# Starting the residual-add semaphore `x_added` at one, with all its waits shifted, and gating the per-layer gain load on it

A Trainium2 kernel in raw Bass, reviewed for correctness before it was run.

## The reference

~~~python
import math
import jax, jax.numpy as jnp
from jax import lax
import numpy as np
D_MODEL = 1024
BATCH = 1
SEQ = 1024
DEPTH = 2
CHUNK = 64
Q_BLOCK = 128
HEAD_DIM = 64
H_SB = 6
H_SW = 6
H_SW_KV = 2
SW_GROUP = H_SW // H_SW_KV
WINDOW = 128
W_CHUNKS = WINDOW // CHUNK
H_DIFF = 4
DIFF_QK_DIM = HEAD_DIM // 2
DIFF_V_DIM = HEAD_DIM
SB_W = H_SB * HEAD_DIM
SW_Q_W = H_SW * HEAD_DIM
SW_KV_W = H_SW_KV * HEAD_DIM
DF_QK_W = H_DIFF * 2 * DIFF_QK_DIM
DF_V_W = H_DIFF * DIFF_V_DIM
IN_WIDTHS = (SB_W, SB_W, SB_W, SW_Q_W, SW_KV_W, SW_KV_W, DF_QK_W, DF_QK_W, DF_V_W)
IN_WIDTH = SB_W * 3 + SW_Q_W + 2 * SW_KV_W + 2 * DF_QK_W + DF_V_W
MIX_WIDTH = SB_W + SW_Q_W + DF_V_W
D_FF = 4 * D_MODEL
NUM_BUCKETS = 32
MAX_DISTANCE = 128
N_BIAS_HEADS = H_SW + H_DIFF
EPS = 1e-6
NEG = -1e30
kernel_name = 'hybrid_stickbreak_swa_sink_diffattn_block'
def _rmsnorm(x, g):
    xf = x.astype(jnp.float32)
    y = xf * lax.rsqrt(jnp.mean(xf * xf, axis=-1, keepdims=True) + EPS)
    return (y * g.astype(jnp.float32)).astype(x.dtype)
def _t5_bucket(rel):
    half = NUM_BUCKETS // 2
    max_exact = half // 2
    ret = jnp.where(rel > 0, half, 0)
    n = jnp.abs(rel)
    nf = jnp.maximum(n, max_exact).astype(jnp.float32)
    large = max_exact + (jnp.log(nf / max_exact) / math.log(MAX_DISTANCE / max_exact)
                         * (half - max_exact)).astype(jnp.int32)
    large = jnp.minimum(large, half - 1)
    return ret + jnp.where(n < max_exact, n, large)
def _to_heads(t, h, d):
    b, s, _ = t.shape
    return t.reshape(b, s, h, d).transpose(0, 2, 1, 3)
def _stick_breaking(q, k, v):
    b, s, _ = q.shape
    nb = s // Q_BLOCK
    q = _to_heads(q, H_SB, HEAD_DIM)
    k = _to_heads(k, H_SB, HEAD_DIM)
    v = _to_heads(v, H_SB, HEAD_DIM)
    qb = q.reshape(b, H_SB, nb, Q_BLOCK, HEAD_DIM).transpose(2, 0, 1, 3, 4)
    starts = jnp.arange(nb, dtype=jnp.int32) * Q_BLOCK
    key_pos = jnp.arange(s, dtype=jnp.int32)
    scale = HEAD_DIM ** -0.5
    def block(args):
        q_blk, start = args
        z = jnp.einsum('bhqd,bhkd->bhqk', q_blk, k).astype(jnp.float32) * scale
        t = start + jnp.arange(Q_BLOCK, dtype=jnp.int32)
        valid = key_pos[None, :] < t[:, None]
        log_stay = jnp.where(valid, jax.nn.log_sigmoid(-z), 0.0)
        after = lax.cumsum(log_stay, axis=3, reverse=True) - log_stay
        w = jnp.where(valid, jnp.exp(jax.nn.log_sigmoid(z) + after), 0.0)
        return jnp.einsum('bhqk,bhkd->bhqd', w.astype(v.dtype), v)
    out = lax.map(block, (qb, starts))
    return out.transpose(1, 0, 3, 2, 4).reshape(b, s, SB_W)
def _sliding_window(q, k, v, sink, rel_bias):
    b, s, _ = q.shape
    nc = s // CHUNK
    band = W_CHUNKS * CHUNK
    q = q.reshape(b, nc, CHUNK, H_SW_KV, SW_GROUP, HEAD_DIM).transpose(0, 3, 4, 1, 2, 5)
    def band_kv(t):
        t = t.reshape(b, nc, CHUNK, H_SW_KV, HEAD_DIM).transpose(0, 3, 1, 2, 4)
        tp = jnp.pad(t, ((0, 0), (0, 0), (W_CHUNKS - 1, 0), (0, 0), (0, 0)))
        return jnp.concatenate([tp[:, :, w:w + nc] for w in range(W_CHUNKS)], axis=3)
    kb = band_kv(k)
    vb = band_kv(v)
    i = jnp.arange(CHUNK, dtype=jnp.int32)[:, None]
    j = jnp.arange(band, dtype=jnp.int32)[None, :]
    rel = j - (W_CHUNKS - 1) * CHUNK - i
    bias = rel_bias[_t5_bucket(rel)][..., :H_SW].astype(jnp.float32)
    bias = bias.transpose(2, 0, 1).reshape(H_SW_KV, SW_GROUP, CHUNK, band)[None, :, :, None]
    c = jnp.arange(nc, dtype=jnp.int32)[:, None, None]
    valid = (c - (W_CHUNKS - 1) + j[None] // CHUNK) >= 0
    sc = jnp.einsum('bhgcid,bhcjd->bhgcij', q, kb).astype(jnp.float32) * (HEAD_DIM ** -0.5) + bias
    sc = jnp.where(valid, sc, NEG)
    sink_b = sink.astype(jnp.float32).reshape(1, H_SW_KV, SW_GROUP, 1, 1, 1)
    m = jnp.maximum(sc.max(axis=-1, keepdims=True), sink_b)
    p = jnp.exp(sc - m)
    p = p / (p.sum(axis=-1, keepdims=True) + jnp.exp(sink_b - m))
    o = jnp.einsum('bhgcij,bhcjd->bhgcid', p.astype(v.dtype), vb)
    return o.transpose(0, 3, 4, 1, 2, 5).reshape(b, s, SW_Q_W)
def _diff_attention(q, k, v, lam_p, gain, lam_init, rel_bias):
    b, s, _ = q.shape
    nb = s // Q_BLOCK
    q = q.reshape(b, s, H_DIFF, 2, DIFF_QK_DIM).transpose(0, 2, 3, 1, 4)
    k = k.reshape(b, s, H_DIFF, 2, DIFF_QK_DIM).transpose(0, 2, 3, 1, 4)
    v = _to_heads(v, H_DIFF, DIFF_V_DIM)
    lp = lam_p.astype(jnp.float32)
    lam = jnp.exp(jnp.sum(lp[0] * lp[1])) - jnp.exp(jnp.sum(lp[2] * lp[3])) + lam_init
    qb = q.reshape(b, H_DIFF, 2, nb, Q_BLOCK, DIFF_QK_DIM).transpose(3, 0, 1, 2, 4, 5)
    starts = jnp.arange(nb, dtype=jnp.int32) * Q_BLOCK
    key_pos = jnp.arange(s, dtype=jnp.int32)
    scale = DIFF_QK_DIM ** -0.5
    def block(args):
        q_blk, start = args
        t = start + jnp.arange(Q_BLOCK, dtype=jnp.int32)
        rel = key_pos[None, :] - t[:, None]
        bias = rel_bias[_t5_bucket(rel)][..., H_SW:].astype(jnp.float32).transpose(2, 0, 1)
        sc = jnp.einsum('bhmqd,bhmkd->bhmqk', q_blk, k).astype(jnp.float32) * scale + bias[None, :, None]
        valid = (key_pos[None, :] // CHUNK) <= (t[:, None] // CHUNK)
        p = jax.nn.softmax(jnp.where(valid, sc, NEG), axis=-1)
        a = p[:, :, 0] - lam * p[:, :, 1]
        return jnp.einsum('bhqk,bhkd->bhqd', a.astype(v.dtype), v)
    o = lax.map(block, (qb, starts))
    o = o.transpose(1, 0, 3, 2, 4).reshape(b, s, H_DIFF, DIFF_V_DIM)
    o = _rmsnorm(o, gain) * (1.0 - lam_init)
    return o.reshape(b, s, DF_V_W)
def setup_inputs(seed: int = 0) -> dict:
    key = jax.random.key(seed)
    ks = jax.random.split(key, 12)
    f32 = jnp.float32
    x = jax.random.normal(ks[0], (BATCH, SEQ, D_MODEL), f32)
    rel_bias = 0.5 * jax.random.normal(ks[1], (NUM_BUCKETS, N_BIAS_HEADS), f32)
    norm1_g = 1.0 + 0.02 * jax.random.normal(ks[2], (DEPTH, D_MODEL), f32)
    w_in = jax.random.normal(ks[3], (DEPTH, D_MODEL, IN_WIDTH), f32) * D_MODEL ** -0.5
    sw_sink = 0.5 * jax.random.normal(ks[4], (DEPTH, H_SW), f32)
    diff_lambda = 0.1 * jax.random.normal(ks[5], (DEPTH, 4, DIFF_QK_DIM), f32)
    diff_norm_g = 1.0 + 0.02 * jax.random.normal(ks[6], (DEPTH, DIFF_V_DIM), f32)
    w_out = jax.random.normal(ks[7], (DEPTH, MIX_WIDTH, D_MODEL), f32) * MIX_WIDTH ** -0.5
    norm2_g = 1.0 + 0.02 * jax.random.normal(ks[8], (DEPTH, D_MODEL), f32)
    w_up = jax.random.normal(ks[9], (DEPTH, D_MODEL, D_FF), f32) * D_MODEL ** -0.5
    w_down = jax.random.normal(ks[10], (DEPTH, D_FF, D_MODEL), f32) * D_FF ** -0.5
    final_g = 1.0 + 0.02 * jax.random.normal(ks[11], (D_MODEL,), f32)
    return {'x': x, 'rel_bias': rel_bias, 'norm1_g': norm1_g, 'w_in': w_in, 'sw_sink': sw_sink,
            'diff_lambda': diff_lambda, 'diff_norm_g': diff_norm_g, 'w_out': w_out,
            'norm2_g': norm2_g, 'w_up': w_up, 'w_down': w_down, 'final_g': final_g}
def reference(x, rel_bias, norm1_g, w_in, sw_sink, diff_lambda, diff_norm_g, w_out,
              norm2_g, w_up, w_down, final_g):
    offsets = []
    acc = 0
    for wdt in IN_WIDTHS[:-1]:
        acc += wdt
        offsets.append(acc)
    for l in range(DEPTH):
        h = _rmsnorm(x, norm1_g[l])
        proj = h @ w_in[l]
        sb_q, sb_k, sb_v, sw_q, sw_k, sw_v, df_q, df_k, df_v = jnp.split(proj, offsets, axis=-1)
        lam_init = 0.8 - 0.6 * math.exp(-0.3 * l)
        mix = jnp.concatenate([
            _stick_breaking(sb_q, sb_k, sb_v),
            _sliding_window(sw_q, sw_k, sw_v, sw_sink[l], rel_bias),
            _diff_attention(df_q, df_k, df_v, diff_lambda[l], diff_norm_g[l], lam_init, rel_bias),
        ], axis=-1)
        x = x + mix @ w_out[l]
        h = _rmsnorm(x, norm2_g[l])
        x = x + jnp.square(jax.nn.relu(h @ w_up[l])) @ w_down[l]
    return _rmsnorm(x, final_g)
_drawn_inputs = setup_inputs
def setup_inputs(seed=0):
    import zlib
    import numpy as np
    out = dict(_drawn_inputs(seed))
    spreads = {}
    factors = {'norm1_g': 2.804, 'sw_sink': 64.0, 'diff_norm_g': 6.01, 'final_g': 7.99, 'norm2_g': 2.7}
    for name, (base, spread) in spreads.items():
        noise = np.random.default_rng([zlib.crc32(name.encode()), seed]).standard_normal(out[name].shape)
        drawn = base * np.exp(spread * noise) if base else spread * noise
        out[name] = __import__('jax').numpy.asarray(drawn.astype(out[name].dtype))
    for name, factor in factors.items():
        out[name] = (out[name] * factor).astype(out[name].dtype)
    return out
~~~

## The kernel before

This version passed the check below.

Parts that the change does not touch are left out, as marked.

~~~python
import concourse.bass as bass
from concourse import mybir
from contextlib import ExitStack
def trunk_program(nc, x_in, weights, norm_gains, small, rel_bias, onehot, out, spill, bias_table, bias_store):
    F32, F32R = mybir.dt.float32, mybir.dt.float32r
    ALU, ACT, AX = mybir.AluOpType, mybir.ActivationFunctionType, mybir.AxisListType
    P = 128
    SEQ, D = x_in.shape
    LAYERS = small.shape[0]
    TT = SEQ // P
    KT = D // P
    HALF = 512
    HALVES = SEQ // HALF
    HD = 64
    EPS = 1e-6
    NEG = -1e30
    LOWEST = -3.0e38
    V_UNITS, QK_UNITS = 6, 14
    PROJ_UNITS = V_UNITS + QK_UNITS
    OUT_UNITS = KT
    BLOCKS, BLOCK_TILES = 8, 4
    UNITS = PROJ_UNITS + OUT_UNITS + 2 * BLOCKS * BLOCK_TILES
    COL_UNITS = PROJ_UNITS + BLOCKS * BLOCK_TILES
    BLOCK_ORDER = [(0, 0), (0, 1), (1, 0), (1, 1), (0, 2), (0, 3), (1, 2), (1, 3)]
    SBQ, SBK, SWQ, SWK, DFQ, DFK = 0, 3, 6, 9, 10, 12
    QK_SCALES = [(0, V_UNITS, 1.0), (SBQ, 3, HD ** -0.5), (SBK, 3, 1.0), (SWQ, 3, HD ** -0.5), (SWK, 1, 1.0),
                 (DFQ, 2, (HD // 2) ** -0.5), (DFK, 2, 1.0)]
    V_SB, V_SW, V_DF = 0, 384, 512
    SW_HEADS, DF_HEADS = 6, 4
    BAND = P + HD
    BIAS_COLS = DF_HEADS * SEQ + SW_HEADS * BAND
    BIAS_CHUNKS = [(c, min(c + HALF, BIAS_COLS)) for c in range(0, BIAS_COLS, HALF)]
    REL0 = SEQ - 1
    SINK, LAMP, GAIN, LAMI = 0, 6, 134, 198
    SB_STEPS = [(p, qh, j) for p in range(3) for qh in range(HALVES) for j in range(4 * qh + 3, -1, -1)]
    NSB = 2 * len(SB_STEPS)
    SB_GROUPS = 3 * HALVES
    N_CONST = 12
    DF_STEPS = [(i, h) for i in range(TT) for h in range(DF_HEADS)]
    def at(layer, per_layer, k):
        return layer * per_layer + k
    def wait_apart(engine, *waits):
        for semaphore, value in waits:
            engine.wait_ge(semaphore, value)
            engine.sem_inc(waits_passed, 1)
    ctx = ExitStack()
    with ctx:
        def sb(name, shape, dt=F32, where=ctx):
            return where.enter_context(nc.sbuf_tensor(name, shape, dt))
        def sem(name):
            return ctx.enter_context(nc.semaphore(name))
# ... lines 52 to 82 left out
        with ExitStack() as a:
            X = sb("X", [P, TT, D], F32, a)
# ... lines 85 to 104 left out
        ps = ctx.enter_context(nc.psum_tensor("ps", [P, 8, HALF], F32))
# ... lines 106 to 127 left out
        tok_done = sem("tok_done")
        x_added = sem("x_added")
        sq_sum = sem("sq_sum")
        rms_ready = sem("rms_ready")
        rstd_ready = sem("rstd_ready")
        xn_ready = sem("xn_ready")
        tr_done = sem("tr_done")
        ht_hi = sem("ht_hi")
# ... lines 136 to 165 left out
        sw_rden = sem("sw_rden")
        sw_tr = sem("sw_tr")
        sw_pt_act = sem("sw_pt_act")
        sw_pt_dve = sem("sw_pt_dve")
        sw_pv = sem("sw_pv")
        sw_out = sem("sw_out")
        sw_otr = sem("sw_otr")
        lam_step = sem("lam_step")
        lam_exp = sem("lam_exp")
        df_s = sem("df_s")
        df_biased = sem("df_biased")
        df_negmax = sem("df_negmax")
        df_exp = sem("df_exp")
        df_fac = sem("df_fac")
        df_comb = sem("df_comb")
        df_tr = sem("df_tr")
        df_pt_act = sem("df_pt_act")
        df_pt_dve = sem("df_pt_dve")
        df_pv = sem("df_pv")
        df_osb = sem("df_osb")
        df_norm = sem("df_norm")
        df_rms_s = sem("df_rms_s")
        df_onorm = sem("df_onorm")
        df_otr = sem("df_otr")
        out_stored = sem("out_stored")
        waits_passed = sem("waits_passed")
        MIX = SB_GROUPS + TT + TT
        XADD = TT * HALVES * (1 + BLOCKS)
        HID = BLOCKS * BLOCK_TILES * HALVES
        WROW = (BLOCK_TILES - 1) * (1 + BLOCKS)
        diag = [n for n in range(NSB) if SB_STEPS[n // 2][2] >= 4 * SB_STEPS[n // 2][1]]
        with_excl = [n for n in range(NSB) if SB_STEPS[n // 2][2] > 0]
        def up_to(these, n):
            return sum(m <= n for m in these)
        def sb_cols(n):
            p, qh, j = SB_STEPS[n // 2]
            c0 = P * max(0, j - 4 * qh)
            return p, qh, j, c0
        def unit_in_block(b, m):
            return PROJ_UNITS + OUT_UNITS + b * 2 * BLOCK_TILES + m
        block = ctx.enter_context(nc.Block())
        @block.sync
        def _(sp):
            sp.dma_start(stage[0:32, 0:2, :].rearrange("p a b -> p (a b)")[:, 0:1152], onehot).then_inc(s_in, 16)
            sp.dma_start(stage[0:32, 1, 1000:1010], rel_bias).then_inc(s_in, 16)
            sp.dma_start(X[:, :, :], x_in.rearrange("(t p) d -> p t d", p=P)).then_inc(x_loaded, 16)
            sp.wait_ge(s_tab_sb, 3)
            sp.dma_start(bias_table, xn[:, :, :].rearrange("p a b -> p (a b)")[0:10, 0:1152]).then_inc(s_tab, 16)
            sp.wait_ge(s_tab, 16)
            for h in range(DF_HEADS):
                src = bass.AP(bias_table.tensor, (SW_HEADS + h) * 1152 + REL0 - (SEQ - P) - (P - 1), [[1, P], [1, SEQ]])
                sp.dma_start(turned[:, h * SEQ:(h + 1) * SEQ], src).then_inc(bias_turned, 16)
            for h in range(SW_HEADS):
                src = bass.AP(bias_table.tensor, h * 1152 + REL0 - HD - (P - 1), [[1, P], [1, BAND]])
                sp.dma_start(turned[:, DF_HEADS * SEQ + h * BAND:DF_HEADS * SEQ + (h + 1) * BAND], src)\
                    .then_inc(bias_turned, 16)
            sp.wait_ge(bias_masked, 3)
            sp.dma_start(bias_store, bias[:, :]).then_inc(bias_stored, 16)
            sp.wait_ge(bias_stored, 16)
            def load_unit(layer, n, parity):
                row = sp.snap(layer * UNITS + n)
                sp.wait_ge(lo_split, row + 1)
                sp.dma_start(stage[:, parity, :], weights[bass.ds(row, 1), :, :].rearrange("a p n -> p (a n)"))\
                    .then_inc(stage_full[parity], 16)
            with sp.Fori(0, LAYERS) as layer:
                gain_row, small_row = sp.snap(2 * layer), sp.snap(layer)
                second_gain_row = sp.snap(2 * layer + 1)
                sp.wait_ge(xn_ready, at(layer, 2 * TT, 0))
                sp.dma_start(gain[:, :], norm_gains[bass.ds(gain_row, 1), :].broadcast_to([P, D]))\
                    .then_inc(gain_loaded, 16)
                sp.dma_start(small_sb[:, :], small[bass.ds(small_row, 1), :].broadcast_to([P, 200]))\
                    .then_inc(small_loaded, 16)
                load_unit(layer, 0, 0)
                load_unit(layer, 1, 1)
                sp.wait_ge(x_loaded, 16)
                sp.wait_ge(x_added, at(layer, XADD, 0))
                sp.dma_start(spill, X[:, :, :]).then_inc(x_spilled, 16)
                wait_apart(sp, (x_spilled, 16 * layer + 16), (xn_ready, at(layer, 2 * TT, TT)))
                sp.dma_start(gain[:, :], norm_gains[bass.ds(second_gain_row, 1), :].broadcast_to([P, D]))\
                    .then_inc(gain_loaded, 16)
                sp.dma_start(bias[:, :], bias_store).then_inc(bias_loaded, 16)
                with sp.Fori(1, (PROJ_UNITS + 2) // 2) as g:
                    load_unit(layer, 2 * g, 0)
                    load_unit(layer, 2 * g + 1, 1)
                sp.wait_ge(mix_lo, at(layer, MIX, MIX))
                sp.dma_start(X[:, 0:2, :], spill[:, 0:2, :]).then_inc(x_back[0], 16)
                sp.dma_start(X[:, 2:TT, :], spill[:, 2:TT, :]).then_inc(x_back[1], 16)
                with sp.Fori((PROJ_UNITS + 2) // 2, UNITS // 2) as g:
                    load_unit(layer, 2 * g, 0)
                    load_unit(layer, 2 * g + 1, 1)
            sp.wait_ge(xn_ready, LAYERS * 2 * TT)
            sp.dma_start(gain[:, :], norm_gains[2 * LAYERS:2 * LAYERS + 1, :].broadcast_to([P, D]))\
                .then_inc(gain_loaded, 16)
            for t in range(TT):
                sp.wait_ge(xn_ready, LAYERS * 2 * TT + t + 1)
                sp.dma_start(out[t * P:(t + 1) * P, :], X[:, t, :]).then_inc(out_stored, 16)
            sp.wait_ge(out_stored, 16 * TT)
        @block.gpsimd
        def _(pool):
            pool.sem_inc(lo_split, 2)
            nc.gpsimd.memset(ident[:, :], 0.0).then_inc(s_eye, 1)
            nc.gpsimd.memset(neg_incl[:, :], -1.0).then_inc(s_eye, 1)
            nc.gpsimd.memset(neg_excl[:, :], -1.0).then_inc(s_eye, 1)
            nc.gpsimd.memset(turn, 0.0).then_inc(s_eye, 1)
            nc.gpsimd.memset(eps[:, :], EPS).then_inc(s_const, 1)
            for first, count, value in [(0, V_UNITS, 1.0)] + [(V_UNITS + a, n, s) for a, n, s in QK_SCALES[1:]]:
                nc.gpsimd.memset(scales[:, first:first + count], value).then_inc(s_const, 1)
            pool.wait_ge(s_eye, 4)
            nc.gpsimd.affine_select(out=turn, in_=turn, compare_op=ALU.not_equal, fill=1.0, base=-(P - 1),
                                    pattern=[[1, P]], channel_multiplier=1).then_inc(s_const, 1)
            nc.gpsimd.affine_select(out=ident[:, :], in_=ident[:, :], compare_op=ALU.not_equal, fill=1.0, base=0,
                                    pattern=[[-1, P]], channel_multiplier=1).then_inc(s_const, 1)
            nc.gpsimd.affine_select(out=neg_incl[:, :], in_=neg_incl[:, :], compare_op=ALU.is_ge, fill=0.0, base=0,
                                    pattern=[[-1, P]], channel_multiplier=1).then_inc(s_const, 1)
            nc.gpsimd.affine_select(out=neg_excl[:, :], in_=neg_excl[:, :], compare_op=ALU.is_gt, fill=0.0, base=0,
                                    pattern=[[1, P]], channel_multiplier=-1).then_inc(s_const, 1)
# ... lines 282 to 284 left out
            def flat(t, s):
                return t[:, s].rearrange("p k c -> p (k c)")
            def keep_earlier_keys(part):
                return nc.gpsimd.affine_select(out=part, in_=part, compare_op=ALU.is_gt, fill=0.0, base=0,
                                               pattern=[[1, P]], channel_multiplier=-1)
            with pool.Fori(0, LAYERS) as layer:
                with pool.Fori(0, PROJ_UNITS // 2) as g:
                    for s in range(2):
# ... lines 293 to 297 left out
                            wait_apart(pool, (sp_ready, at(layer, NSB, n + 1)))
                            keep_earlier_keys(sp_sb[:, n % 4, c0:c0 + P]).then_inc(sp_masked, 1)
                    for n in (2 * i - 2, 2 * i - 1):
                        if n in diag:
                            c0 = sb_cols(n)[3]
                            wait_apart(pool, (w_ready, at(layer, NSB, n + 1)))
                            keep_earlier_keys(z_sb[:, n % 6, c0:c0 + P]).then_inc(w_masked, 1)
                for m in range(OUT_UNITS):
                    hi, lo = (wrow_hi, wrow_lo) if m < BLOCK_TILES else (hid_hi, hid_lo)
                    split_lo(layer, PROJ_UNITS + m, m % 2, hi[:, m % BLOCK_TILES], lo[:, m % BLOCK_TILES])
                with pool.Fori(0, BLOCKS) as b:
                    for m, (row, k) in enumerate(BLOCK_ORDER):
                        if row:
                            split_lo(layer, unit_in_block(b, m), m % 2, wrow_hi[:, k], wrow_lo[:, k])
                        else:
                            split_lo(layer, unit_in_block(b, m), m % 2, flat(wcol_hi, k % 2), flat(wcol_lo, k % 2))
        @block.scalar
        def _(act):
            act.wait_ge(s_const, N_CONST)
            act.wait_ge(bias_mm, len(BIAS_CHUNKS))
            def split_hi(layer, n, parity, hi):
                act.wait_ge(stage_full[parity], at(layer, 8 * UNITS, 8 * (n - parity) + 16))
                nc.scalar.activation(hi, stage[:, parity, :], ACT.Copy).then_inc(hi_split, 1)
            def flat(t, s):
                return t[:, s].rearrange("p k c -> p (k c)")
            def norm_sum(layer, norm, t):
                q = 2 * TT * layer + TT * norm + t
                nc.scalar.activation(junk[:, :], X[:, t, :], ACT.Square, accum_out=ssq[:, t:t + 1]).then_inc(sq_sum, 1)
                act.wait_ge(sq_sum, q + 1)
                nc.scalar.activation(rms[:, t:t + 1], ssq[:, t:t + 1], ACT.Sqrt, bias=eps[:, :], scale=1.0 / D)\
                    .then_inc(rms_ready, 1)
            def norm_hi(layer, norm, t):
                for c in range(2):
                    bank = 4 + 2 * (t % 2) + c
                    act.wait_ge(tr_done, 4 * TT * layer + 2 * TT * norm + 2 * t + c + 1)
                    nc.scalar.activation(act_hi[:, 4 * c:4 * c + 4, t * P:(t + 1) * P],
                                         ps[:, bank, :].rearrange("p (k c) -> p k c", k=4), ACT.Copy)\
                        .then_inc(ht_hi, 1)
            with act.Fori(0, LAYERS) as layer:
                act.wait_ge(x_loaded, 16)
                act.wait_ge(x_added, at(layer, XADD, 0))
                for t in range(2):
                    norm_sum(layer, 0, t)
                split_hi(layer, 0, 0, flat(wcol_hi, 0))
                split_hi(layer, 1, 1, flat(wcol_hi, 1))
                for t in range(TT):
                    norm_hi(layer, 0, t)
                    if t + 2 < TT:
                        norm_sum(layer, 0, t + 2)
                act.wait_ge(x_spilled, 16 * layer + 16)
                def proj_step(n, s, slot, last=False):
                    U = at(layer, COL_UNITS, n)
                    if not last:
                        act.wait_ge(half_done, 2 * U + 6)
                        split_hi(layer, n + 2, s, flat(wcol_hi, s))
                    act.wait_ge(half_done, 2 * U + 5)
                    nc.scalar.activation(qk[:, bass.ds(slot, 1), 0:HALF].rearrange("p a n -> p (a n)"),
                                         ps[:, 2 * s, :], ACT.Copy, scale=scales[:, bass.ds(n, 1)])\
                        .then_inc(evac[0], 1)
                with act.Fori(0, V_UNITS // 2) as g:
                    for s in range(2):
                        proj_step(2 * g + s, s, 2 * g + s + 8)
                for kb in range(TT):
                    act.wait_ge(vt_done, at(layer, 2 * TT, 2 * kb + 1))
                    nc.scalar.activation(v[:, kb, 0:512], ps[:, 4 + 2 * (kb % 2), :], ACT.Copy).then_inc(v_even, 1)
                with act.Fori(V_UNITS // 2, PROJ_UNITS // 2 - 1) as g:
                    for s in range(2):
                        proj_step(2 * g + s, s, 2 * g + s - V_UNITS)
                for s in range(2):
                    proj_step(PROJ_UNITS - 2 + s, s, QK_UNITS - 2 + s, last=True)
                act.preload_act_table_set("natural_log_exp_and_others")
                def softplus_parts(i):
                    for s in range(2):
                        n = 2 * i + s
                        c0 = sb_cols(n)[3]
                        act.wait_ge(z_copied, at(layer, NSB, n + 1))
                        if n >= 4:
                            act.wait_ge(sp_ready, at(layer, NSB, n - 3))
                        nc.scalar.activation(e_sb[:, n % 4, c0:], z_sb[:, n % 6, c0:], ACT.Abs).then_inc(z_abs, 1)
                    for s in range(2):
                        n = 2 * i + s
# ... lines 379 to 425 left out
                        lo = 0 if i else P
                        nc.scalar.activation(sw_pt[:, 2 * b:2 * b + 2, lo:],
                                             ps[:, 4 + b, :].rearrange("p (h c) -> p h c", h=2)[:, :, lo:], ACT.Copy)\
                            .then_inc(sw_pt_act, 1)
                    act.wait_ge(sw_otr, at(layer, TT, i + 1))
                    nc.scalar.activation(act_hi[:, 3:6, i * P:(i + 1) * P],
                                         ps[:, 7, 0:384].rearrange("p (k c) -> p k c", k=3), ACT.Copy)\
                        .then_inc(mix_hi, 1)
                act.wait_ge(lam_step, at(layer, 4, 2))
                nc.scalar.activation(lam[:, 2:4], lam[:, 0:2], ACT.Exp).then_inc(lam_exp, 1)
                def df_probs(u):
                    i, h = DF_STEPS[u]
                    n = P * (i + 1)
                    act.wait_ge(df_negmax, at(layer, len(DF_STEPS), u + 1))
                    for m in range(2):
                        pr = df_p[:, u % 2, m, 0:n]
                        nc.scalar.activation(pr, pr, ACT.Exp, bias=df_stat[:, u % 2, 1, m:m + 1],
                                             accum_out=df_stat[:, u % 2, 2, m:m + 1]).then_inc(df_exp, 1)
                df_probs(0)
                for u in range(len(DF_STEPS)):
                    if u + 1 < len(DF_STEPS):
                        df_probs(u + 1)
                    i, h = DF_STEPS[u]
                    n = min(P * (i + 1), HALF)
                    act.wait_ge(df_tr, at(layer, len(DF_STEPS), u + 1))
                    if u >= 2:
                        act.wait_ge(df_pv, at(layer, len(DF_STEPS), u - 1))
                    nc.scalar.activation(df_pt[:, u % 2, 0:n], ps[:, 4, 0:n], ACT.Copy).then_inc(df_pt_act, 1)
                act.wait_ge(df_norm, at(layer, 3, 2))
                nc.scalar.activation(df_rms, df_ssq, ACT.Sqrt, bias=eps[:, :], scale=1.0 / HD)\
                    .then_inc(df_rms_s, 1)
                for i in range(TT):
                    act.wait_ge(df_otr, at(layer, TT, i + 1))
                    nc.scalar.activation(act_hi[:, 6:8, i * P:(i + 1) * P],
                                         ps[:, 4 + i % 4, 0:256].rearrange("p (k c) -> p k c", k=2), ACT.Copy)\
                        .then_inc(mix_hi, 1)
                act.wait_ge(mix_lo, at(layer, MIX, MIX))
                for m in range(OUT_UNITS):
                    split_hi(layer, PROJ_UNITS + m, m % 2, (wrow_hi if m < BLOCK_TILES else hid_hi)[:, m % BLOCK_TILES])
                for t in range(TT):
                    act.wait_ge(x_added, at(layer, XADD, 2 * t + 2))
                    norm_sum(layer, 1, t)
                for t in range(TT):
                    norm_hi(layer, 1, t)
                with act.Fori(0, BLOCKS) as b:
                    def col_unit(m, k):
                        U = at(layer, COL_UNITS, PROJ_UNITS + b * BLOCK_TILES + k)
                        act.wait_ge(half_done, 2 * U + 2)
                        split_hi(layer, unit_in_block(b, m - m % 2) + m % 2, m % 2, flat(wcol_hi, k % 2))
                    def row_unit(m, k):
                        if k < BLOCK_TILES - 1:
                            act.wait_ge(wrow_free, at(layer, WROW, b * (BLOCK_TILES - 1) + k + 1))
                        else:
                            act.wait_ge(tok_done, at(layer, XADD, 16 + 16 * b))
                        split_hi(layer, unit_in_block(b, m - m % 2) + m % 2, m % 2, wrow_hi[:, k])
                    def hidden(k):
                        U = at(layer, COL_UNITS, PROJ_UNITS + b * BLOCK_TILES + k)
                        e0 = at(layer, HID, 2 * BLOCK_TILES * b + 2 * k)
                        for half in range(2):
                            act.wait_ge(half_done, 2 * U + 5 + half)
                            act.wait_ge(relu_sq, e0 + half + 1)
                            nc.scalar.activation(xn[:, half, 0:HALF], ps[:, 2 * (k % 2) + half, :], ACT.Relu)\
                                .then_inc(evac[half], 1)
                        for half in range(2):
                            act.wait_ge(relu_sq, e0 + half + 3)
                            nc.scalar.activation(hid_hi[:, k, half * HALF:(half + 1) * HALF],
                                                 xn[:, half, HALF:2 * HALF], ACT.Copy).then_inc(hid_hi_s, 1)
                    col_unit(0, 0)
                    col_unit(1, 1)
                    row_unit(2, 0)
                    row_unit(3, 1)
                    hidden(0)
                    col_unit(4, 2)
                    hidden(1)
                    col_unit(5, 3)
                    row_unit(6, 2)
                    row_unit(7, 3)
                    hidden(2)
                    hidden(3)
            act.wait_ge(x_added, LAYERS * XADD)
            for t in range(TT):
                norm_sum(LAYERS, 0, t)
        @block.vector
        def _(dve):
            dve.sem_inc(relu_sq, 2)
            dve.sem_inc(hid_lo_s, 2)
            dve.sem_inc(evac[0], 2)
            dve.sem_inc(evac[1], 2)
            dve.wait_ge(s_const, N_CONST)
            table = xn[:, :, :].rearrange("p a b -> p (a b)")
            for c in range(3):
                dve.wait_ge(s_tab_mm, c + 1)
                nc.vector.tensor_copy(table[0:10, 384 * c:384 * (c + 1)], ps[0:10, c, 0:384]).then_inc(s_tab_sb, 1)
            for c, (first, end) in enumerate(BIAS_CHUNKS):
                dve.wait_ge(bias_mm, c + 1)
                nc.vector.tensor_copy(bias[:, first:end], ps[:, c % 8, 0:end - first]).then_inc(bias_sb, 1)
            dve.wait_ge(bias_sb, len(BIAS_CHUNKS))
            nc.vector.memset(df_bias[0:64, :, SEQ - HD:SEQ], NEG).then_inc(bias_masked, 1)
            nc.vector.memset(sw_bias[0:64, :, P:BAND], NEG).then_inc(bias_masked, 1)
            nc.vector.memset(sw_bias[64:128, :, 0:HD], NEG).then_inc(bias_masked, 1)
            def norm_apply(layer, norm, t, final=False):
                q = 2 * TT * layer + TT * norm + t
                dve.wait_ge(rms_ready, q + 1)
                nc.vector.reciprocal(rstd[:, t:t + 1], rms[:, t:t + 1]).then_inc(rstd_ready, 1)
                dve.wait_ge(rstd_ready, q + 1)
                dve.wait_ge(gain_loaded, 32 * layer + 16 * norm + 16)
                if t >= 2 and not final:
                    dve.wait_ge(tr_done, 4 * TT * layer + 2 * TT * norm + 2 * (t - 2) + 2)
                nc.vector.scalar_tensor_tensor(out=X[:, t, :] if final else xn[:, t % 2, :], in0=X[:, t, :],
                                               scalar=rstd[:, t:t + 1], in1=gain[:, :], op0=ALU.mult, op1=ALU.mult)\
                    .then_inc(xn_ready, 1)
            def norm_lo(layer, norm, t):
                for c in range(2):
                    bank = 4 + 2 * (t % 2) + c
                    dve.wait_ge(ht_hi, 4 * TT * layer + 2 * TT * norm + 2 * t + c + 1)
                    nc.vector.tensor_tensor(act_lo[:, 4 * c:4 * c + 4, t * P:(t + 1) * P],
                                            ps[:, bank, :].rearrange("p (k c) -> p k c", k=4),
                                            act_hi[:, 4 * c:4 * c + 4, t * P:(t + 1) * P], ALU.subtract)\
                        .then_inc(ht_lo, 1)
            with dve.Fori(0, LAYERS) as layer:
                for t in range(2):
                    norm_apply(layer, 0, t)
                for t in range(TT):
                    norm_lo(layer, 0, t)
                    if t + 2 < TT:
# ... lines 551 to 667 left out
                NDF = len(DF_STEPS)
# ... lines 669 to 742 left out
                def add_x(t, half, bank, done):
                    dve.wait_ge(tok_done, done)
                    cols = X[:, t, half * HALF:(half + 1) * HALF]
                    nc.vector.tensor_tensor(cols, ps[:, bank, :], cols, ALU.add).then_inc(x_added, 1)
                dve.wait_ge(x_back[0], 16 * layer + 16)
                for t in range(TT):
                    if t == 2:
                        dve.wait_ge(x_back[1], 16 * layer + 16)
                    for half in range(2):
                        add_x(t, half, 2 * (t % 2) + half, at(layer, XADD, 2 * t + half + 1))
                for t in range(2):
                    norm_apply(layer, 1, t)
# ... lines 755 to 758 left out
                with dve.Fori(0, BLOCKS) as b:
                    for k in range(BLOCK_TILES):
                        U = at(layer, COL_UNITS, PROJ_UNITS + b * BLOCK_TILES + k)
# ... lines 762 to 772 left out
                    for g in range(TT // 2):
                        for t in (2 * g, 2 * g + 1):
                            for half in range(2):
                                q = 2 * t + half
                                bank = 4 * (1 - g % 2) + 2 * (t % 2) + half
                                add_x(t, half, bank, at(layer, XADD, 16 + 16 * b + q + 1))
            for t in range(TT):
                norm_apply(LAYERS, 0, t, final=True)
        @block.tensor
        def _(pe):
            pe.sem_inc(half_done, 4)
            pe.wait_ge(s_in, 32)
            pe.wait_ge(s_const, N_CONST)
# ... lines 786 to 797 left out
            def three(dst, lhs, rhs, first, last):
                nc.tensor.matmul(dst, lhs[0], rhs[0], start=first, stop=False)
                nc.tensor.matmul(dst, lhs[0], rhs[1], start=False, stop=False)
                return nc.tensor.matmul(dst, lhs[1], rhs[0], start=False, stop=last)
            def norm_transpose(layer, norm, t):
                pe.wait_ge(xn_ready, 2 * TT * layer + TT * norm + t + 1)
                for c in range(2):
                    bank = 4 + 2 * (t % 2) + c
# ... lines 806 to 819 left out
            with pe.Fori(0, LAYERS) as layer:
# ... lines 821 to 945 left out
                NDF = len(DF_STEPS)
# ... lines 947 to 967 left out
                    for kt in range(i + 1):
                        last = nc.tensor.matmul(ps[:, 6 + i % 2, HD * h:HD * (h + 1)],
                                                df_pt[:, u % 2, kt * P:(kt + 1) * P],
                                                v[:, kt, V_DF + HD * h:V_DF + HD * (h + 1)],
                                                start=(kt == 0), stop=(kt == i))
                    last.then_inc(df_pv, 1)
                pe.wait_ge(mix_lo, at(layer, MIX, SB_GROUPS + TT))
                df_scores(0)
                for u in range(NDF):
                    i, h = DF_STEPS[u]
                    if u + 1 < NDF:
                        df_scores(u + 1)
                    pe.wait_ge(df_comb, at(layer, 2 * NDF, 2 * u + 2))
                    if u >= 1:
                        pe.wait_ge(df_pt_act, at(layer, NDF, u))
                        if u > 16:
                            pe.wait_ge(df_pt_dve, at(layer, 16, u - 16))
                    for kt in range(i + 1):
                        last = nc.tensor.transpose(ps[:, 4 + kt // 4, (kt % 4) * P:(kt % 4 + 1) * P],
                                                   df_p[:, u % 2, 0, kt * P:(kt + 1) * P], ident[:, :])
                    last.then_inc(df_tr, 1)
                    if u >= 1:
                        df_values(u - 1)
                df_values(NDF - 1)
                pe.wait_ge(df_osb, at(layer, TT, TT))
                for i in range(TT):
                    pe.wait_ge(df_onorm, at(layer, 2 * TT, TT + i + 1))
                    if i >= 4:
                        pe.wait_ge(mix_lo, at(layer, MIX, SB_GROUPS + TT + i - 3))
                    for k in range(2):
                        last = nc.tensor.transpose(
                            ps[:, 4 + i % 4, k * P:(k + 1) * P],
                            df_sq[:, 4 * i + 2 * k:4 * i + 2 * k + 2, :].rearrange("p g d -> p (g d)"), ident[:, :])
                    last.then_inc(df_otr, 1)
                pe.wait_ge(mix_lo, at(layer, MIX, MIX))
                for t in range(TT):
                    toks = slice(t * P, (t + 1) * P)
                    for half in range(2):
                        cols = slice(half * HALF, (half + 1) * HALF)
                        if t >= 2:
                            pe.wait_ge(x_added, at(layer, XADD, 2 * (t - 2) + half + 1))
                        for k in range(KT):
                            if t == 0 and half == 0:
                                pe.wait_ge(lo_split, at(layer, UNITS, PROJ_UNITS + k + 3))
                            hi, lo = (wrow_hi, wrow_lo) if k < BLOCK_TILES else (hid_hi, hid_lo)
                            kk = k % BLOCK_TILES
                            last = three(ps[:, 2 * (t % 2) + half, :], (act_hi[:, k, toks], act_lo[:, k, toks]),
                                         (hi[:, kk, cols], lo[:, kk, cols]), k == 0, k == KT - 1)
                            if t == TT - 1 and half == 1 and k < BLOCK_TILES - 1:
                                last.then_inc(wrow_free, 1)
                        last.then_inc(tok_done, 1)
                for t in range(TT):
                    norm_transpose(layer, 1, t)
                wait_apart(pe, (ht_lo, 4 * TT * layer + 4 * TT))
                with pe.Fori(0, BLOCKS) as b:
                    pe.wait_ge(x_added, at(layer, XADD, 16 + 16 * b))
                    for k in range(BLOCK_TILES):
                        m = BLOCK_ORDER.index((0, k))
                        pe.wait_ge(lo_split, at(layer, UNITS, unit_in_block(b, m) + 3))
                        column_unit(at(layer, COL_UNITS, PROJ_UNITS + BLOCK_TILES * b + k), k % 2)
                    for g in range(TT // 2):
                        if g == 1:
                            for half in range(2):
                                pe.wait_ge(evac[half], at(layer, COL_UNITS, PROJ_UNITS + BLOCK_TILES * b + 6))
                        if g >= 2:
                            pe.wait_ge(x_added, at(layer, XADD, 16 + 16 * b + 4 * (g - 1)))
                        for k in range(BLOCK_TILES):
                            m = BLOCK_ORDER.index((1, k))
                            if g == 0:
                                pe.wait_ge(lo_split, at(layer, UNITS, unit_in_block(b, m) + 3))
                                pe.wait_ge(hid_lo_s, at(layer, HID, 2 * BLOCK_TILES * b + 2 * k + 4))
                            for t in (2 * g, 2 * g + 1):
                                toks = slice(t * P, (t + 1) * P)
                                for half in range(2):
                                    cols = slice(half * HALF, (half + 1) * HALF)
                                    bank = 4 * (1 - g % 2) + 2 * (t % 2) + half
                                    last = three(ps[:, bank, :], (hid_hi[:, k, toks], hid_lo[:, k, toks]),
                                                 (wrow_hi[:, k, cols], wrow_lo[:, k, cols]),
                                                 k == 0, k == BLOCK_TILES - 1)
                                    if k == BLOCK_TILES - 1:
                                        last.then_inc(tok_done, 1)
                            if g == TT // 2 - 1 and k < BLOCK_TILES - 1:
                                last.then_inc(wrow_free, 1)
_IN_WIDTHS = (384, 384, 384, 384, 128, 128, 256, 256, 256)
def kernel(**inputs):
    import numpy as np
    import concourse.bacc as _bacc
    from concourse.bass_utils import run_bass_kernel_spmd as _run
    g = {k: np.asarray(v) for k, v in inputs.items()}
    x = g["x"]
    seq, d = x.shape[1:]
    layers = g["w_in"].shape[0]
    starts = np.concatenate([[0], np.cumsum(_IN_WIDTHS)])
    sbq, sbk, sbv, swq, swk, swv, dfq, dfk, dfv = [np.arange(starts[i], starts[i + 1]) for i in range(9)]
    swq = np.concatenate([swq[64 * h:64 * h + 64] for h in (0, 3, 1, 4, 2, 5)])
    order = np.concatenate([sbv, swv, dfv, sbq, sbk, swq, swk, dfq, dfk])
    def columns(w, cols):
        w = w[:, cols].reshape(d // 128, 128, len(cols) // 128, 128)
        return w.transpose(2, 1, 0, 3).reshape(len(cols) // 128, 128, d)
    parts = []
    for l in range(layers):
        parts.append(columns(g["w_in"][l], order))
        parts.append(g["w_out"][l].reshape(8, 128, d))
        up = columns(g["w_up"][l], np.arange(4 * d))
        down = g["w_down"][l].reshape(-1, 128, d)
        for b in range(8):
# ... lines 1074 to 1090 left out
    args = [nc.dram_tensor(k, a.shape, f32, kind="ExternalInput").ap() for k, a in arrays.items()]
    out = nc.dram_tensor("out", (seq, d), f32, kind="ExternalOutput").ap()
    spill = nc.dram_tensor("spill", (128, seq // 128, d), f32, kind="Internal").ap()
    table = nc.dram_tensor("bias_table", (10, 1152), f32, kind="Internal").ap()
    store = nc.dram_tensor("bias_store", (128, 4 * seq + 6 * 192), f32, kind="Internal").ap()
    trunk_program(nc, *args, out, spill, table, store)
    r = _run(nc, [arrays], core_ids=[0])
    return r.results[0]["out"].reshape(x.shape)
~~~

## The change

The vector engine now gives `x_added` one increment at the start, and a helper `added(layer, k)` adds that offset to every wait, so the wait at the start of the first layer has a real increment behind it. The sync engine's first wait of each layer moves from `xn_ready` to `x_added`. The gain row, the small parameters and the first weight units therefore load once the previous layer's last residual add has finished. The arithmetic and the data layout stay as they were.

~~~diff
--- before.py
+++ after.py
@@ -202,8 +202,10 @@
             c0 = P * max(0, j - 4 * qh)
             return p, qh, j, c0
         def unit_in_block(b, m):
             return PROJ_UNITS + OUT_UNITS + b * 2 * BLOCK_TILES + m
+        def added(layer, k):
+            return layer * XADD + k + 1
         block = ctx.enter_context(nc.Block())
         @block.sync
         def _(sp):
             sp.dma_start(stage[0:32, 0:2, :].rearrange("p a b -> p (a b)")[:, 0:1152], onehot).then_inc(s_in, 16)
@@ -229,17 +231,17 @@
                     .then_inc(stage_full[parity], 16)
             with sp.Fori(0, LAYERS) as layer:
                 gain_row, small_row = sp.snap(2 * layer), sp.snap(layer)
                 second_gain_row = sp.snap(2 * layer + 1)
-                sp.wait_ge(xn_ready, at(layer, 2 * TT, 0))
+                sp.wait_ge(x_added, added(layer, 0))
                 sp.dma_start(gain[:, :], norm_gains[bass.ds(gain_row, 1), :].broadcast_to([P, D]))\
                     .then_inc(gain_loaded, 16)
                 sp.dma_start(small_sb[:, :], small[bass.ds(small_row, 1), :].broadcast_to([P, 200]))\
                     .then_inc(small_loaded, 16)
                 load_unit(layer, 0, 0)
                 load_unit(layer, 1, 1)
                 sp.wait_ge(x_loaded, 16)
-                sp.wait_ge(x_added, at(layer, XADD, 0))
+                sp.wait_ge(x_added, added(layer, 0))
                 sp.dma_start(spill, X[:, :, :]).then_inc(x_spilled, 16)
                 wait_apart(sp, (x_spilled, 16 * layer + 16), (xn_ready, at(layer, 2 * TT, TT)))
                 sp.dma_start(gain[:, :], norm_gains[bass.ds(second_gain_row, 1), :].broadcast_to([P, D]))\
                     .then_inc(gain_loaded, 16)
@@ -334,9 +336,9 @@
                                          ps[:, bank, :].rearrange("p (k c) -> p k c", k=4), ACT.Copy)\
                         .then_inc(ht_hi, 1)
             with act.Fori(0, LAYERS) as layer:
                 act.wait_ge(x_loaded, 16)
-                act.wait_ge(x_added, at(layer, XADD, 0))
+                act.wait_ge(x_added, added(layer, 0))
                 for t in range(2):
                     norm_sum(layer, 0, t)
                 split_hi(layer, 0, 0, flat(wcol_hi, 0))
                 split_hi(layer, 1, 1, flat(wcol_hi, 1))
@@ -462,9 +464,9 @@
                 act.wait_ge(mix_lo, at(layer, MIX, MIX))
                 for m in range(OUT_UNITS):
                     split_hi(layer, PROJ_UNITS + m, m % 2, (wrow_hi if m < BLOCK_TILES else hid_hi)[:, m % BLOCK_TILES])
                 for t in range(TT):
-                    act.wait_ge(x_added, at(layer, XADD, 2 * t + 2))
+                    act.wait_ge(x_added, added(layer, 2 * t + 2))
                     norm_sum(layer, 1, t)
                 for t in range(TT):
                     norm_hi(layer, 1, t)
                 with act.Fori(0, BLOCKS) as b:
@@ -501,13 +503,14 @@
                     row_unit(6, 2)
                     row_unit(7, 3)
                     hidden(2)
                     hidden(3)
-            act.wait_ge(x_added, LAYERS * XADD)
+            act.wait_ge(x_added, added(LAYERS, 0))
             for t in range(TT):
                 norm_sum(LAYERS, 0, t)
         @block.vector
         def _(dve):
+            dve.sem_inc(x_added, 1)
             dve.sem_inc(relu_sq, 2)
             dve.sem_inc(hid_lo_s, 2)
             dve.sem_inc(evac[0], 2)
             dve.sem_inc(evac[1], 2)
@@ -1004,9 +1007,9 @@
                     toks = slice(t * P, (t + 1) * P)
                     for half in range(2):
                         cols = slice(half * HALF, (half + 1) * HALF)
                         if t >= 2:
-                            pe.wait_ge(x_added, at(layer, XADD, 2 * (t - 2) + half + 1))
+                            pe.wait_ge(x_added, added(layer, 2 * (t - 2) + half + 1))
                         for k in range(KT):
                             if t == 0 and half == 0:
                                 pe.wait_ge(lo_split, at(layer, UNITS, PROJ_UNITS + k + 3))
                             hi, lo = (wrow_hi, wrow_lo) if k < BLOCK_TILES else (hid_hi, hid_lo)
@@ -1019,9 +1022,9 @@
                 for t in range(TT):
                     norm_transpose(layer, 1, t)
                 wait_apart(pe, (ht_lo, 4 * TT * layer + 4 * TT))
                 with pe.Fori(0, BLOCKS) as b:
-                    pe.wait_ge(x_added, at(layer, XADD, 16 + 16 * b))
+                    pe.wait_ge(x_added, added(layer, 16 + 16 * b))
                     for k in range(BLOCK_TILES):
                         m = BLOCK_ORDER.index((0, k))
                         pe.wait_ge(lo_split, at(layer, UNITS, unit_in_block(b, m) + 3))
                         column_unit(at(layer, COL_UNITS, PROJ_UNITS + BLOCK_TILES * b + k), k % 2)
@@ -1029,9 +1032,9 @@
                         if g == 1:
                             for half in range(2):
                                 pe.wait_ge(evac[half], at(layer, COL_UNITS, PROJ_UNITS + BLOCK_TILES * b + 6))
                         if g >= 2:
-                            pe.wait_ge(x_added, at(layer, XADD, 16 + 16 * b + 4 * (g - 1)))
+                            pe.wait_ge(x_added, added(layer, 16 + 16 * b + 4 * (g - 1)))
                         for k in range(BLOCK_TILES):
                             m = BLOCK_ORDER.index((1, k))
                             if g == 0:
                                 pe.wait_ge(lo_split, at(layer, UNITS, unit_in_block(b, m) + 3))
~~~

## The check

The check is the build for the chip, then a run in the instruction-level simulator with its race detector on. The run must end, and the outputs must be finite and agree with the reference within bounds. The ways it can end:

A. it passes
B. a data race: two accesses to the same memory (SBUF, PSUM or DRAM) that nothing orders, a PSUM bank conflict among them
C. a semaphore race: a wait that different increments can meet, or an increment or clear that is not ordered with a wait and can change what the wait sees
D. deadlock or hang: instructions wait on each other for ever, whether the build finds the cycle, the simulator stops, or the run times out
E. NaN or inf turns up in an output or on the way
F. wrong values: finite, but they differ from the reference by more than the check allows
G. a read of memory that was never written or still holds another tile's data, or an access out of bounds
H. the build refuses the kernel: no space, an operand or instruction that the hardware rules do not allow, or a check of the builder such as low-precision accumulation
I. the chip stops the program with an error

## The review, before the run

**Increments against waits on `x_added`.**
- `XADD = TT * HALVES * (1 + BLOCKS)` is 8·2·9 = 144. Per layer, DVE does 16 adds after the output projection and 8·16 = 128 in the blocks, so the count matches.
- With `dve.sem_inc(x_added, 1)` the value is 1 before layer 0, 145 after it and 289 at the end.
- `added(l, 0)` gives 1 and 145, and `added(LAYERS, 0)` gives 289. Each is met exactly when the previous layer's adds are done.

**Are all visible waiters shifted?**
- SP: both layer-start waits.
- ACT: the layer start, `2 * t + 2`, and the final wait.
- PE: `2 * (t - 2) + half + 1`, `16 + 16 * b`, and `16 + 16 * b + 4 * (g - 1)`.
- The remaining `at(layer, XADD, ...)` uses are `row_unit` and the `done` argument of `add_x`. Both wait on `tok_done`, which got no offset, so they must stay unshifted.
- An unshifted wait would be one add too early. For example, at g = 2 the PE could overwrite a bank before the fourth add had read it. None is visible.

**The replaced wait in SP.**
- Loading `gain` for layer l must follow the layer l−1 `norm_apply(layer, 1, t)` reads. `xn_ready >= 16l` used to guarantee this.
- The new chain starts with `norm_apply` incrementing `xn_ready`. PE waits for each t in `norm_transpose(layer, 1, t)` before any block matmul.
- Those matmuls increment `tok_done`, `add_x` waits on it, and its completion raises `x_added` to 144l + 1.
- Every old condition is implied, so the `gain` overwrite is ordered and so are successive increments of `gain_loaded`.
- `small_sb` is last used in attention, earlier still.

**Deadlock.**
- In layer 0 SP and ACT wait for 1. It comes from DVE's first instruction, ahead of `dve.wait_ge(s_const, N_CONST)`.
- In layer 1 SP waits for 145 before loading units 0 and 1. By then it has issued every layer 0 unit, both gain loads and both `x_back` loads, and the remaining adds need nothing later from SP.
- ACT waits for the same 145 before the next layer's norm, so the later load closes no cycle.

**Semaphore races.**
- Only DVE increments `x_added`. The initial increment precedes the first add by a long chain: SP and ACT pass their layer-0 waits, then `x_back` is loaded, then the add runs.
- Layer 1 increments likewise need `x_back[0] >= 32`, which SP issues after its wait for 145.
- `relu_sq` already uses a DVE start increment followed by increments on DVE instructions, and that passed.

**PSUM and buffer reuse.**
- Block g = 0 uses banks 4–7 and g = 1 uses banks 0–3. g = 2 needs four adds of the block and g = 3 needs eight; both sides moved by one, so these hold.
- The block-start wait still covers all 16 previous adds before `column_unit` writes banks 0–3.
- The in-place adds on `X` are ordered between blocks through PE's wait and `tok_done`.
- The spill at the layer start still follows all adds, and the store to `spill` follows the earlier `x_back` reads through those adds.
- Stage reuse is still guarded by `sp.wait_ge(lo_split, row + 1)`.

**Build and numerics.** `layer * XADD + k + 1` is the same kind of expression as `at`, with one more constant. No operand, shape, dtype or arithmetic changes, and nothing new is read unwritten.

**Least trusted place.** It is the SP layer-start wait, because it now relies on a transitive order. The chain above closes it. The remaining doubt is an `x_added` wait in the omitted PE or DVE lines. Their role does not call for one: PE enters a layer through `xn_ready`, which already follows ACT's shifted wait.

Chances: A 88%, B 4%, C 3%, D 2%, E 0.5%, F 1%, G 0.5%, H 0.5%, I 0.5%.

Forecast: A

## The result

The version passed the check.

## Which parts matter

Each of these was run through the same check:

- the change without its part at lines 233 to 241 (from `sp.wait_ge(xn_ready, at(layer, 2 * TT, 0))`) of the kernel before: failed with a data race ("RaceCondition: Single-core race (core 0) / READ(X) without proper synchronization with prior op WRITE(X) which is DVE instruction #1107, but this READ is only synchronized with DVE instructions through #1106. The current op is SDMA packets on HWDGE queue of SP (qSPDynamicHW) engines 0,1,2,3,4,5,6,7,8,9,10,11,12,13,14,15 (#118 on engine 0). / Prior Instruction I-5497 : DVE TensorTensor wait:S[tok_done]>=R[DVE_tmp_5494] out=[dt.float32@X_set+7680:[[8192, 128], [1, 512]]] in=[dt.float32@ps_set+1536:[[4096, 128], [1, 512]], dt.float32@X_set+7680:[[8192, 128]")
- the change without its part at lines 338 to 466 (from `act.wait_ge(x_added, at(layer, XADD, 0))`) of the kernel before: failed with a data race ("RaceCondition: Single-core race (core 0) / WRITE(X) without proper synchronization with prior op READ(X) which is Activation instruction #569, but this WRITE is only synchronized with Activation instructions through #568. / Prior Instruction I-2326 : ACT Activation wait:S[x_added]>=R[Activation_tmp_2323] out=[dt.float32@junk_set:[[1024, 128], [1, 1024]], dt.float32@ssq_set:[[8, 128], [1, 1]]] in=[dt.float32@X_set:[[8192, 128], [1, 1024]], 0, 1, 0] func=ActivationFunctionType.Square  update:S[sq_sum]++1")
- the change without its part at lines 1023 to 1033 (from `pe.wait_ge(x_added, at(layer, XADD, 16 + 16 * b))`) of the kernel before: failed with a data race ("PsumBankConflict: PSUM bank conflict (core 0): PE WRITE(ps) and the earlier DVE READ(ps) both use PSUM bank 7, partitions 0-31, and nothing orders them: the earlier instruction is DVE instruction #871 and engine PE is only synchronized with DVE instructions through #870. Two engines may not access one 2048-byte PSUM bank within the same 32-partition quadrant at the same time, reads included and whether or not their bytes overlap (here partitions 0-127 on DVE and 0-127 on PE): the bank is one single-ported RAM per partition and the hardware does not arbit")

## Why

The starting increment adds one to `x_added` for the whole run. DVE still makes 16 + 8·16 = 144 adds per layer, so the value is 1 before layer 0, 145 after it and 289 at the end. `added(layer, k)` puts the same one on the wait side. Every visible wait on `x_added` was shifted, so each still means "k adds of this layer are done". The waits on `tok_done` in `add_x` and `row_unit` kept their old numbers, and `tok_done` got no offset. Had they been shifted too, the sixteenth add of layer 0 would wait for a `tok_done` of 17, which PE reaches only after that add (not run).

The slip that threatens such a change is a consumer left on the old number. Three runs put parts of the old numbering back, and each failed as a race.

**SP, layer start.** `sp.dma_start(spill, X[:, :, :])` reads all of X. This run puts both SP waits back, so in layer 1 the spill waits for `x_added` at 144, which the counter shows after 143 adds. The tool names an add at X offset 7680 = 7·1024 + 512, so t = 7, half = 1, reading ps offset 1536, which is bank 3. That is the position of a layer's last add. The shifted wait asks for 145 and includes it.

**ACT.** The part covers the layer-start wait and the `2 * t + 2` wait. The named activation squares 1024 columns from X offset 0, so t = 0. With the old number, the second norm's wait for t = 0 asks for 2 in layer 0. That is met after one add, while the second half of `X[:, 0, :]` is still to be written. The report, a write to X not ordered after that read, fits this. The printed message does not show the writer, so this is a reading of the code.

**PE, down-projection.** The part covers the block-start wait and the g ≥ 2 wait. The tool reports PE writing bank 7 against a DVE read. In g = 0 and g = 2, bank 7 belongs to odd t, half 1: 4 + 2 + 1. With the old number, g = 2 starts after three adds of the block, and the fourth (t = 1, half 1) still reads bank 7. Block starts write banks 0–3, so the message points to the g ≥ 2 wait.

**The changed first wait in SP.** It now waits for `x_added` at 144·layer + 1, that is for 144·layer adds, instead of `xn_ready` at 16·layer. Nothing is lost. PE takes every second-norm `xn_ready` in `norm_transpose(layer, 1, t)` before its block matmuls. Those raise `tok_done`, `add_x` waits on that, and the add raises `x_added`. The previous layer's reads of `gain` are therefore finished. No cycle arises: by that wait SP has issued every load of the previous layer, and the remaining adds need nothing later from SP.

**The first layer.** SP and ACT wait for 1, and `dve.sem_inc(x_added, 1)` stands ahead of every DVE wait. Without it SP would stop before any load of layer 0, and DVE's first add needs `x_back[0]` from SP. By the code that is a deadlock (not run).

**Not settled.** The runs drop whole parts, so the block-start wait, the ACT layer-start wait and the switch from `xn_ready` were not tested alone. The final `added(LAYERS, 0)` wait and the PE wait at `t >= 2` have no run of their own.

## On a chip

No run on a chip is shown. The Trainium skill's "PSUM — Partial Sum Buffer" says the chip does not arbitrate when two engines access one bank in the same 32-partition quadrant at once but raises an error, so the order rests on the same semaphore waits there. What the later gain and weight loads cost in time is open, and nothing shown speaks to it.

## The review in hindsight

The forecast was right. The deciding step was the list of waiters followed by "An unshifted wait would be one add too early", with the example that at g = 2 PE could overwrite a bank before the fourth add had read it. The run without the PE part reported a conflict on bank 7, the bank that fourth add reads.

Keeping `tok_done` apart from `x_added` was also right, since only the latter got the offset. The transitive chain for the replaced SP wait agrees with the passing run, which reported no race on `gain`.

One shortfall is real but small. The review named the SP layer-start wait as least trusted because of the switch away from `xn_ready`, and worked out the slip only for PE. The run without the SP part failed on the spill's read of X, but it put both SP waits back and so does not test the switch. With `xn_ready` in the first wait and 144 in the second, the spill can miss the last add. In the changed code the first wait already asks for 145, so the second alone at 144 would not let the spill through early (by the code, not run).

## What to carry to other kernels

When a semaphore gets a starting increment, list every wait on it across all engines and shift each one. A wait left at the old number can be met early by the size of the offset, one add here, unless an earlier wait on the same engine already covers it; in three runs here that was a data race or a PSUM bank conflict. Work the slip out with the buffer or bank that the last producer touches, and leave waits on semaphores without the offset as they are. When a wait is moved to another semaphore, write down the chain by which the new condition implies the old one.
